# A change to a kernel

A Trainium2 kernel in raw Bass. Each change is traced through the code before it is run; then its result is given, and at the end why.

## The inputs

From the reference program:

~~~python
D_MODEL = 2048
BATCH = 1
SEQ = 256
DEPTH = 2
CHUNK = 64
EPS = 1e-6
D_POOL = D_MODEL // 2
POOL_WINDOWS = (2, 4, 8, 16)
N_POOL_GROUPS = len(POOL_WINDOWS)
POOL_GROUP = D_POOL // N_POOL_GROUPS
D_CONV = D_MODEL // 2
CONV_K = 31
D_AB_IN = D_POOL + 2 * D_CONV
D_SHORT = D_MODEL
SHORT_K = 3
D_FF = 4 * D_MODEL
N_EVEN = (DEPTH + 1) // 2
N_ODD = DEPTH // 2
DEPTH_2 = 1
N_ATT_HEADS = 8
HEAD_DIM = 128
ATT_WIDTH = N_ATT_HEADS * HEAD_DIM
MOBA_BLOCK = 256
MOBA_TOPK = 3
Q_CHUNK = 128
N_SGU_GROUPS = 8
SGU_GROUP_DIM = 128
SGU_WIDTH = N_SGU_GROUPS * SGU_GROUP_DIM
SGU_CHUNK = 128
IN_SPLITS = (ATT_WIDTH, ATT_WIDTH, ATT_WIDTH, ATT_WIDTH,
             SGU_WIDTH, SGU_WIDTH, SGU_WIDTH,
             D_MODEL, D_MODEL)
IN_WIDTH = 4 * ATT_WIDTH + 3 * SGU_WIDTH + 2 * D_MODEL
NEG_INF = -1e30
_drawn_inputs = setup_inputs
def setup_inputs(seed=0):
    out = dict(first_inputs(seed))
    for name, value in second_inputs(seed + 1).items():
        if name != "x":
            out[name + "_2"] = value
    return out
def setup_inputs(seed=0):
    import zlib
    import numpy as np
    out = dict(_drawn_inputs(seed))
    spreads = {}
    factors = {'ffn_pre_g': 2.84,
     'ffn_post_g': 3.299,
     'conv_ln_g': 4.443,
     'conv_ln_b': 5.141,
     'norm_g_2': 8.0,
     'q_norm_g_2': 30.011,
     'k_norm_g_2': 30.722,
     'sgu_norm_g_2': 27.69,
     'b_spatial_2': 5.959}
    for name, (base, spread) in spreads.items():
        noise = np.random.default_rng([zlib.crc32(name.encode()), seed]).standard_normal(out[name].shape)
        drawn = base * np.exp(spread * noise) if base else spread * noise
        out[name] = __import__('jax').numpy.asarray(drawn.astype(out[name].dtype))
    for name, factor in factors.items():
        out[name] = (out[name] * factor).astype(out[name].dtype)
    return out
~~~

## The kernel

This version passes the check below. Parts that the changes do not touch are left out, as marked.

~~~python
import numpy as np
import concourse.bass as bass
from concourse import mybir
from concourse.alu_op_type import AluOpType as ALU
from collections import namedtuple
from contextlib import ExitStack
F32 = mybir.dt.float32
F32R = mybir.dt.float32r
ACT = mybir.ActivationFunctionType
AXIS = mybir.AxisListType
P = 128
TOK = 256
NT = TOK // P
D = 2048
CH = 512
GK = CH // P
NG = D // CH
# ... lines 18 to 21 left out
D_FF = 4 * D
FF_BLOCK = 1024
NB = D_FF // FF_BLOCK
WINDOWS = (2, 4, 8, 16)
HEADS = 8
HD = 128
HPC = CH // HD
SCALE = float(HD) ** -0.5
GELU_A = 0.044715
GELU_B = 2.0 * (2.0 / np.pi) ** 0.5
W_ATT = HEADS * HD
RAW_SLOTS = 3
SPLIT_SLOTS = 6
HELD = 4
# ... lines 36 to 41 stand in the diff
ROWS = {}
_at = 0
for _name, _n in (("mix_pre0", 16), ("mix_pre1", 16), ("ffn_pre0", 16), ("ffn_pre1", 16), ("pre2", 16),
                  ("pool_scale", 8), ("conv_b", 8), ("ln_g", 8), ("ln_b", 8), ("b_spatial", 8),
# ... lines 46 to 51 left out
COL_CONV = N_ROWS
# ... lines 53 to 61 left out
def up_chunk(layer, b, j):
    return (C_M0, C_M1)[layer] + (j if b == 0 else 2 + 6 * (b - 1) + j)
def down_chunk(layer, b, n):
    return (C_M0, C_M1)[layer] + (44 + n if b == NB - 1 else 2 + 6 * b + 2 + n)
def chunk_table(t):
    table = [None] * N_CHUNKS
    def put(c, w, row0, nk, col0, buf, group0, halves, by_token=False):
        table[c] = Chunk(w, row0, nk, col0, buf, group0, halves, by_token)
    def pre(p):
# ... lines 71 to 80 left out
    for layer in range(2):
        w1, w2 = t["ffn_w1"][layer], t["ffn_w2"][layer]
        for b in range(NB):
            for j in range(2):
                put(up_chunk(layer, b, j), w1, 0, 16, b * FF_BLOCK + j * CH, "A", 0, pre(1 + 2 * layer))
            for n in range(NG):
                put(down_chunk(layer, b, n), w2, b * FF_BLOCK, 8, n * CH, "B", (2 * b) % NG,
                    lambda g, layer=layer, b=b: ("h", layer, b, g - (2 * b) % NG), b == NB - 1 and n == NG - 1)
# ... lines 89 to 131 left out
        if k >= 2 and (k % 2 == 1 or k == last[b]):
            yield b, k // 2
        if k == last[b]:
            yield b, "join"
# ... lines 136 to 142 stand in the diff
    yield from [("rows",)]
    yield from [("vg", q) for q in range(4)]
    for j in two:
        yield from [("win", j, h) for h in two] + [("mix", j, h) for h in two]
    yield from [("ln", tt, h) for tt in two for h in two]
    yield from [("silu", j, h) for j in two for h in two]
    for layer in two:
        yield from pre_fills(1 + 2 * layer)
        yield from [("h", layer, b, j, h) for b in range(NB) for j in two for h in two]
        if layer == 0:
            yield from pre_fills(2)
            for j in range(NG):
                yield from [("cu", j, h) for h in two] + [("bg", j, h) for h in two]
    yield from pre_fills(4)
    yield from [("qk", r, h) for r in range(4) for h in two]
    yield from [("ws", h) for h in two]
    for r in range(8, 14):
        for i in range(8):
            if (r, i) in ((11, 1), (13, 1)):
                yield from [("sgu", (r - 11) // 2, tt) for tt in two]
            if (r, i) == (12, 3):
                yield from [("zb", 0, h) for h in two]
            for task, h in att_tasks(r, i):
                if task == "scores":
                    yield ("sc", h)
                elif task == "turn":
                    yield ("pt", h)
                elif task == "values":
                    yield ("av", h)
                elif task == "out":
                    yield from [("ao", h, half) for half in two]
    yield from [("zb", 1, h) for h in two]
    yield from [("merged", g, h) for g in range(NG) for h in two]
class Signal:
    def __init__(self, sem, keys):
        self.sem, self.at, self.said = sem, {k: n + 1 for n, k in enumerate(keys)}, 0
    def of(self, *key):
        return self.at[key]
# ... lines 181 to 184 left out
def build(nc, t):
    ctx = ExitStack()
    with ctx:
# ... lines 188 to 191 left out
        def signal(name, keys):
            return Signal(semaphore(name), list(keys))
# ... lines 194 to 197 left out
        for first, end in zip(STAGE[:-1], STAGE[1:]):
            rest = first
            if first > 0:
                for half in range(2):
                    SEQ += [(c, 4 * half + i) for c in (first, first + 1) for i in range(4)]
                rest = first + 2
            while rest < end:
                if rest in (6, 10):
                    for half in range(2):
                        SEQ += [(c, 2 * half + i) for c in (rest, rest + 1) for i in range(2)]
                    rest += 2
                else:
                    SEQ += [(rest, i) for i in range(n_steps[rest])]
                    rest += 1
        STEPS = len(SEQ)
        POS = {step: s for s, step in enumerate(SEQ)}
        S0 = [POS[c, 0] for c in range(N_CHUNKS)] + [STEPS]
        S_END = [POS[c, n_steps[c] - 1] + 1 for c in range(N_CHUNKS)]
        STEPS_PER_LOAD = GK // STEP_K
        LOADS = STEPS // STEPS_PER_LOAD
        x = sbuf("x_res", NT * D).rearrange("p (t d) -> p t d", t=NT)
        acc_flat = sbuf("acc", NT * D)
        acc = acc_flat.rearrange("p (t d) -> p t d", t=NT)
        gain_row = sbuf("gain_row", D)
        conv_in_flat = sbuf("conv_in", 8 * (TOK + CONV_K - 1))
        conv_out_flat = sbuf("conv_out", 9 * TOK)
# ... lines 224 to 233 left out
        halves = {}
# ... lines 235 to 251 left out
        tap_slots = [prod_rows, scores_flat[:, 0:2 * TOK]]
        SPAD = SHORT_K - 1
        short_in = conv_in_flat[:, 0:GK * (TOK + SPAD)].rearrange("p (b t) -> p b t", b=GK)
        short_out = conv_out_flat[:, 0:GK * TOK].rearrange("p (b t) -> p b t", b=GK)
        q_T = acc_flat[:, 0:HEADS * TOK].rearrange("p (h t) -> p h t", h=HEADS)
        k_T = acc_flat[:, HEADS * TOK:2 * HEADS * TOK].rearrange("p (h t) -> p h t", h=HEADS)
# ... lines 258 to 263 stand in the diff
        merged = acc
        small_at, small_cols = {}, {}
        def cols(n, *key):
            if key not in small_cols:
                at = sum(small_at.values())
# ... lines 269 to 272 left out
        def par_col(name, k):
            at = (ROWS[name] if name in ROWS else name) + k
# ... lines 275 to 282 left out
        two = range(2)
# ... lines 284 to 286 left out
        def evicted_by(c):
# ... lines 288 to 291 left out
            for layer in two:
                if c in [up_chunk(layer, b, j) for b in range(NB) for j in two] + [down_chunk(layer, 0, n) for n in range(NG)]:
                    return "ACT"
                if c in [down_chunk(layer, b, n) for b in range(1, NB - 1) for n in range(NG)]:
                    return "DVE"
            if c < C_M1:
                return "DVE" if (c - C_L1) % 3 == 1 else "ACT"
            r = c - C_L2
# ... lines 300 to 308 stand in the diff
        sum_made = signal("sum_made", [(p, n, tt) for p in range(4) for n in range(NG) for tt in tiles])
        par_made = signal("par_made", [("first",)] + [("rows", b) for b in range(4)])
        hi_cast = signal("hi_cast", CAST)
        stat_made = signal("stat_made", [(p, tt) for p in range(5) for tt in tiles])
        conv_fed = signal("conv_fed", [("vg", q) for q in range(4)] + [("cu", j, h) for j in range(NG) for h in two])
        POOL_ADDS = list(pool_adds(ACT_TAPS))
# ... lines 315 to 327 left out
        lo_cast = signal("lo_cast", CAST)
        ROOTS = [("pre", 0), ("ln", 0), ("ln", 1)]
        for p in range(4):
            ROOTS += [("post", p, 0), ("post", p, 1), ("pre", p + 1)]
        ROOTS += [("qk", r) for r in range(4)] + [("vb", j) for j in two]
        total_made = signal("total_made", [k for k in ROOTS if k[0] in ("post", "qk", "vb", "ln")])
        mean_made = signal("mean_made", ROOTS)
        acc_made = signal("acc_made", [(p, n, tt) for p in range(4) for n in range(NG) for tt in tiles])
# ... lines 336 to 341 stand in the diff
        aff_made = signal("aff_made", [(j, h) for j in two for h in two])
        silu_made = signal("silu_made", [(j, h) for j in two for h in two])
        short_made = signal("short_made", [(j, k, b) for j in range(NG) for k in range(SHORT_K) for b in range(GK)])
        y_made = signal("y_made", [(j, h) for j in range(NG) for h in two])
        normed = signal("normed", [("qk", r) for r in range(4)] + [("vb", j) for j in two])
# ... lines 347 to 360 left out
        squared = signal("squared", [(l, b, j, tt) for l in two for b in range(NB) for j in two for tt in tiles])
# ... lines 362 to 372 left out
        def aux_done(key):
            kind = key[0]
            if kind == "first":
# ... lines 376 to 382 stand in the diff
            said = {"win": pooled_made, "ln": ln_made, "silu": aff_made, "bg": y_made, "qk": qk_made, "ws": ws_made,
                    "sgu": sgu_made, "sc": masked, "pt": probs_made}
            if kind in said:
                return said[kind].sem, said[kind].of(*key[1:])
# ... lines 387 to 399 left out
        def z_done(key):
            kind, rest = key[0], key[1:]
            if kind == "rows":
# ... lines 403 to 409 stand in the diff
                return aux_filled.sem, aux_filled.of("silu", 1, 1)
            if kind == "qk_tmp":
                return total_made.sem, total_made.of("qk", *rest)
            if kind == "vb_tmp":
                return total_made.sem, total_made.of("vb", *rest)
            if kind == "gelu":
                return gelu_made.sem, gelu_made.of(*rest)
            if kind == "zb_tmp":
                return zb_gated.sem, zb_gated.of(*rest, 1)
            if kind == "ga":
                return dve_took.sem, dve_took.of(C_L2 + 16 + 4 * rest[0], 1)
            return merged_added.sem, merged_added.of(*rest, 1)
        def z_slot(*key):
            return Z_N[key] % Z_SLOTS
# ... lines 424 to 442 left out
        def wait_chunk(e, c, tt):
            if chunks[c].by_token and tt == 0:
                e.wait_ge(tile0_done.sem, tile0_done.of(c))
            else:
                e.wait_ge(step_done, S_END[c])
# ... lines 448 to 455 left out
        LOADED = []
        for n in range(LOADS):
            before = LOADED[n - RAW_SLOTS] if n >= RAW_SLOTS else 0
# ... lines 459 to 461 left out
        def sync_program(e):
            def load_x(g):
                e.dma_start(x[:, :, g * CH:(g + 1) * CH], x_dram[:, :, g * CH:(g + 1) * CH]).then_inc(x_loaded[g], 16)
            def load_weights(n):
# ... lines 466 to 470 left out
                dst = w_raw[:, slot, :].rearrange("p (k c) -> p k c", k=GK)
                pieces = [(col0, CH)] if c >= 4 else [(col0, QUARTER), (col0 + D_POOL, QUARTER)]
                at_col = 0
                for col, width in pieces:
                    src = w[row:row + GK * P, col:col + width].rearrange("(k p) c -> p k c", p=P)
                    e.dma_start(dst[:, :, at_col:at_col + width], src).then_inc(raw_loaded[slot], 16)
                    at_col += width
            def load_gain(p):
                src = (t["mix_post_g"][0], t["ffn_post_g"][0], t["mix_post_g"][1], t["ffn_post_g"][1])[p]
                if p == 0:
                    e.wait_ge(aux_filled.sem, aux_filled.of("win", 1, 1))
# ... lines 482 to 513 left out
                    sem, value = z_free("ws")
# ... lines 515 to 527 left out
        def since(c, i, before):
            return POS[c, i] - S_END[before]
# ... lines 530 to 558 left out
        def step_matmuls(e, c, i, which, done):
# ... lines 560 to 562 left out
            for k in range(STEP_K):
                kt = GK * ch.group0 + i * STEP_K + k
                wh, wl = (v[:, slot, k * CH:(k + 1) * CH] for v in (w_hi, w_lo))
                for tt in which:
                    tok = slice(tt * P, (tt + 1) * P)
# ... lines 568 to 571 left out
                    ins = e.matmul(ps, hi[:, kt, tok], wh, start=False, stop=last)
# ... lines 573 to 592 left out
        def pe_program(e):
            def aux_begin(*key):
                free = aux_free(*key)
# ... lines 596 to 599 left out
            def turn(src, *key):
                for h in two:
                    view = aux_begin(*key, h).rearrange("p (k t) -> p k t", k=2)
                    for k in two:
                        for tt in tiles:
                            f = (2 * h + k) * P
                            ins = e.transpose(view[:, k, tt * P:(tt + 1) * P], src(tt, slice(f, f + P)), ident)
                    ins.then_inc(aux_filled(*key, h), 1)
            def turn_x(p, g):
# ... lines 609 to 613 left out
            def turn_tile(p, g, tt):
                e.wait_ge(x_made.sem, x_made.of(p - 1, g, tt))
                for h in two:
                    b4 = aux_begin("pre", p, g, tt, h)
                    for k in two:
                        f = g * CH + (2 * h + k) * P
                        ins = e.transpose(b4[:, k * P:(k + 1) * P], x[:, tt, f:f + P], ident)
                    ins.then_inc(aux_filled("pre", p, g, tt, h), 1)
# ... lines 622 to 642 left out
            def turn_z(slot, *key):
                turn(lambda tt, f: z[:, slot, tt, f], *key)
# ... lines 645 to 648 left out
            for c, i in matmul_steps(e, 0):
                if c == 0 and i in (0, 2, 4):
                    turn_x(0, 1 + i // 2)
                if (c, i) == (0, 5):
                    e.wait_ge(par_loaded, 16 * 13)
                    b4 = aux_begin("rows")
                    for b, n in enumerate(ROW_BLOCKS):
                        ins = e.transpose(b4[:, b * P:b * P + n], rows[0:n, b * P:(b + 1) * P], ident[0:n, 0:n])
                    ins.then_inc(aux_filled("rows"), 1)
                if 1 <= c <= 4 and i == 2:
# ... lines 659 to 661 left out
                    for k in two:
                        for tt in tiles:
                            ins = e.transpose(view[:, k, tt * P:(tt + 1) * P], z[:, z_slot("v", q), tt, k * P:(k + 1) * P], ident)
                    ins.then_inc(aux_filled("vg", q), 1)
# ... lines 666 to 669 left out
                if (c, i) == (8, 2):
                    e.wait_ge(tap_done.sem, tap_done.of(*DVE_TAPS[-1]))
                    e.wait_ge(tap_added.sem, tap_added.of(*POOL_ADDS[-1]))
                    for tt in tiles:
                        for h in two:
                            b4 = aux_begin("ln", tt, h)
                            for b in range(4):
                                ins = e.transpose(b4[:, b * P:(b + 1) * P], conv_out[:, 4 * h + b, tt * P:(tt + 1) * P], ident)
                            ins.then_inc(aux_filled("ln", tt, h), 1)
                if (c, i) in ((9, 1), (10, 0)):
                    j = c - 9
# ... lines 681 to 687 stand in the diff
                if c == C_L1 + 1 and i in (0, 2):
                    turn_x(2, 2 + i // 2)
                if part == 2 and j < NG and i == 1:
                    e.wait_ge(dve_took.sem, dve_took.of(c - 1, 1))
                    turn_z(z_slot("c", j), "cu", j)
                if part == 0 and 0 < j <= NG and i == 1:
# ... lines 694 to 700 stand in the diff
                if r == 1 and i in (0, 2):
                    turn_x(4, 2 + i // 2)
                for q in range(4):
                    if since(c, i, C_L2 + q) == 3:
                        e.wait_ge(normed.sem, normed.of("qk", q))
                        turn_z(z_slot("qk", q), "qk", q)
                if (r, i) == (5, 3):
                    e.wait_ge(ws_kept.sem, ws_kept.of())
                    raw = z_flat[z_slot("ws")].rearrange("p (g c) -> p g c", g=HEADS)
                    for h in two:
                        b4 = aux_begin("ws", h)
                        for g in range(4):
                            ins = e.transpose(b4[:, g * P:(g + 1) * P], raw[:, 4 * h + g, :], ident)
                        ins.then_inc(aux_filled("ws", h), 1)
                if (r, i) in ((11, 1), (13, 1)):
# ... lines 716 to 718 left out
                    for tt in tiles:
                        b4 = aux_begin("sgu", j, tt)
                        for k in range(HPC):
                            g = HPC * j + k
                            ins = e.matmul(b4[:, k * HD:(k + 1) * HD], ws_T[:, g, :], vg[:, tt, g * HD:(g + 1) * HD],
                                           start=True, stop=True)
                        ins.then_inc(aux_filled("sgu", j, tt), 1)
# ... lines 726 to 737 left out
        def windows(e, aux_begin, j):
# ... lines 739 to 741 left out
            for h in two:
                g = 2 * j + h
                view = aux_begin("win", j, h).rearrange("p (k t) -> p k t", k=2)
                for k in two:
                    f = slice((2 * h + k) * P, (2 * h + k + 1) * P)
                    e.matmul(view[:, k, :], z[:, u, 0, f], band0[:, g, :], start=True, stop=False)
                    ins = e.matmul(view[:, k, P:], z[:, u, 1, f], band1[:, g, :], start=False, stop=True)
                ins.then_inc(aux_filled("win", j, h), 1)
        def mix_pooled(e, aux_begin, j):
            e.wait_ge(pool_w_loaded, 16)
            pooled = z_flat[z_slot("p", j)].rearrange("p (c t) -> p c t", c=GK)
            for h in two:
                g = 2 * j + h
                view = aux_begin("mix", j, h).rearrange("p (k t) -> p k t", k=2)
                e.wait_ge(pooled_made.sem, pooled_made.of(j, h))
                for e_ in two:
                    for k in two:
# ... lines 759 to 774 stand in the diff
                e.wait_ge(qk_made.sem, qk_made.of(3, 1))
                e.matmul(ps[:, 0:TOK], q_T[:, h, P:TOK], k_T[:, h, :], start=True, stop=True)
                e.matmul(ps[:, TOK:3 * P], q_T[:, h, 0:P], k_T[:, h, 0:P], start=True,
                         stop=True).then_inc(aux_filled("sc", h), 1)
            elif task == "turn":
                b4 = aux_begin("pt", h)
                e.wait_ge(exp_made.sem, exp_made.of(h))
                for b in range(3):
                    ins = e.transpose(b4[:, b * P:(b + 1) * P], scores[:, h % 2, b * P:(b + 1) * P], ident)
                ins.then_inc(aux_filled("pt", h), 1)
# ... lines 785 to 796 left out
        def act_program(e):
            at = [0]
            def scaled(c, out, func=ACT.Copy, free=None):
                e.wait_ge(root_made.sem, root_made.of("pre", layer_of(c)))
                if free is not None:
                    sem, value = free
# ... lines 803 to 807 left out
            def to_z(c, func, *key):
                s = z_slot(*key)
                scaled(c, lambda tt: z[:, s, tt, :], func, z_free(*key))
            def hi_scaled(buf, kt, gains, *key):
# ... lines 812 to 814 left out
                e.activation(halves[buf][0][:, kt + 1, :], view[:, 1, :], ACT.Copy, scale=gains[1]).then_inc(hi_cast(*key), 1)
            def hi_x(p, g):
                for h in two:
                    kt = GK * g + 2 * h
                    hi_scaled("A", kt, [par_col(PRE_COL[p], kt + k) for k in two], "pre", p, g, h)
            def hi_tile(p, g, tt):
                for h in two:
                    b4 = aux_bank("pre", p, g, tt, h)
                    e.wait_ge(aux_filled.sem, aux_filled.of("pre", p, g, tt, h))
                    for k in two:
                        kt = GK * g + 2 * h + k
                        ins = e.activation(halves["A"][0][:, kt, tt * P:(tt + 1) * P], b4[:, k * P:(k + 1) * P],
                                           ACT.Copy, scale=par_col(PRE_COL[p], kt))
                    ins.then_inc(hi_cast("pre", p, g, tt, h), 1)
            def hi_plain(buf, group, *key):
                for h in two:
                    view = aux_bank(*key, h).rearrange("p (k t) -> p k t", k=2)
                    kt = GK * group + 2 * h
                    e.wait_ge(aux_filled.sem, aux_filled.of(*key, h))
                    e.activation(halves[buf][0][:, kt:kt + 2, :], view, ACT.Copy).then_inc(hi_cast(*key, h), 1)
            def statistics(p):
                for tt in tiles:
# ... lines 837 to 841 left out
                    e.activation(acc[:, tt, :], x[:, tt, :], ACT.Square,
                                 accum_out=cols(NT, "ss", p)[:, tt:tt + 1]).then_inc(stat_made(p, tt), 1)
            def squares(p, n, tt):
# ... lines 845 to 847 left out
            def copy_acc(c, n):
                for tt in tiles:
                    wait_chunk(e, c, tt)
                    e.activation(acc[:, tt, n * CH:(n + 1) * CH], main_bank(c, tt), ACT.Copy).then_inc(act_took(c, tt), 1)
# ... lines 852 to 861 left out
            def early(p, c, i):
# ... lines 863 to 869 left out
            e.activation(par[:, FIRST_COL:FIRST_COL + 16], aux_bank("first")[:, 0:16], ACT.Copy).then_inc(par_made("first"), 1)
# ... lines 871 to 875 left out
            for c, i in split_steps(e, 0, split_hi, at):
# ... lines 877 to 888 left out
                if (c, i) == (0, 5):
                    e.wait_ge(aux_filled.sem, aux_filled.of("rows"))
                    col = 0
                    for b, n in enumerate(ROW_BLOCKS):
                        e.activation(par[:, col:col + n], aux_bank("rows")[:, b * P:b * P + n],
                                     ACT.Copy).then_inc(par_made("rows", b), 1)
# ... lines 895 to 897 left out
                if 1 <= c <= 4 and i == 2:
# ... lines 899 to 901 left out
                    e.activation(conv_in[:, 2 * q:2 * q + 2, PAD:], aux_bank("vg", q).rearrange("p (k t) -> p k t", k=2),
                                 ACT.Copy).then_inc(conv_fed("vg", q), 1)
                if (c, i) in ((5, 1), (6, 0)):
# ... lines 905 to 908 left out
                    for h in two:
                        e.wait_ge(aux_filled.sem, aux_filled.of("win", j, h))
                        e.activation(pooled[:, 2 * h:2 * h + 2, :], aux_bank("win", j, h).rearrange("p (k t) -> p k t", k=2),
                                     ACT.Copy).then_inc(pooled_made(j, h), 1)
                if (c, i) in ((5, 2), (6, 1)):
                    j = c - 5
                    for h in two:
                        kt = 4 * j + 2 * h
                        hi_scaled("B", kt, [par_col("pool_scale", kt + k) for k in two], "mix", j, h)
                for tap in taps_at(ACT_TAPS, POS[c, i], ACT_TAP_TO):
                    act_tap(e, *tap)
                if (c, i) == (8, 2):
                    act_norm(e, 0)
                    act_norm(e, 1)
# ... lines 923 to 929 stand in the diff
                last = i == n_steps[c] - 1
                if j < NG and last and part == 0:
                    to_z(c, ACT.Copy, "c", j)
                if j < NG and last and part == 2:
                    to_z(c, ACT.Copy, "b", j)
# ... lines 935 to 939 left out
                if part == 2 and j < NG and i == 1:
                    if j == 0:
                        e.wait_ge(set_up.sem, set_up.of("spad"))
                    else:
                        e.wait_ge(short_made.sem, short_made.of(j - 1, SHORT_K - 1, GK - 1))
                    for h in two:
                        e.wait_ge(aux_filled.sem, aux_filled.of("cu", j, h))
                        e.activation(short_in[:, 2 * h:2 * h + 2, SPAD:],
                                     aux_bank("cu", j, h).rearrange("p (k t) -> p k t", k=2),
                                     ACT.Copy).then_inc(conv_fed("cu", j, h), 1)
                if part == 0 and 0 < j <= NG and i == 1:
                    for h in two:
                        kt = GK * (j - 1) + 2 * h
                        e.wait_ge(y_made.sem, y_made.of(j - 1, h))
# ... lines 954 to 960 stand in the diff
                if i == n_steps[c] - 1:
                    if r < 4:
                        to_z(c, ACT.Copy, "qk", r)
                        act_square(e, z[:, z_slot("qk", r), :, :], (act_took.sem, act_took.of(c, 1)), "qk", r)
                    elif r < 6:
                        j = r - 4
                        scaled(c, lambda tt: v_tok[:, tt, j * CH:(j + 1) * CH], ACT.Copy,
                               (gained.sem, gained.of(3, NG - 1, 1)))
# ... lines 969 to 975 stand in the diff
                    elif r in (10, 12):
                        j = (r - 10) // 2
                        act_gelu(e, r, z[:, z_slot("ub", j), :, :], z_free("ub", j))
# ... lines 979 to 986 left out
                for q in range(4):
                    if since(c, i, C_L2 + q) == 3:
                        dst, name = ((q_T, "q_g"), (k_T, "k_g"))[q // 2]
                        for h in two:
                            head = HPC * (q % 2) + 2 * h
                            e.wait_ge(aux_filled.sem, aux_filled.of("qk", q, h))
                            e.activation(dst[:, head:head + 2, :], aux_bank("qk", q, h).rearrange("p (k t) -> p k t", k=2),
                                         ACT.Copy, scale=par_col(name, 0)).then_inc(qk_made(q, h), 1)
                if (r, i) == (5, 3):
                    for h in two:
                        e.wait_ge(aux_filled.sem, aux_filled.of("ws", h))
                        e.activation(ws_flat[:, h * CH:(h + 1) * CH], aux_bank("ws", h), ACT.Copy).then_inc(ws_made(h), 1)
# ... lines 999 to 1009 left out
                for task, h in att_tasks(r, i):
                    if task == "exp":
                        for n, part in enumerate((scores[:, h % 2, TOK:3 * P], scores[:, h % 2, 0:TOK])):
                            e.wait_ge(bias_made.sem, bias_made.of(h))
                            ins = e.activation(part, part, ACT.Exp, bias=cols(2, "bias", h)[:, n:n + 1], scale=SCALE,
                                               accum_out=cols(2, "total", h)[:, n:n + 1])
                        ins.then_inc(exp_made(h), 1)
                    elif task == "turn":
# ... lines 1018 to 1020 left out
                        e.activation(probs_T[:, 0:3 * P], aux_bank("pt", h)[:, 0:3 * P], ACT.Copy).then_inc(probs_made(h), 1)
# ... lines 1022 to 1028 left out
        def act_gate(e, q):
            s = z_slot("v", q)
            e.wait_ge(root_made.sem, root_made.of("pre", 0))
            free = z_free("v", q)
            if free is not None:
                sem, value = free
# ... lines 1035 to 1039 left out
        def act_tap(e, b, k):
            src, w = conv_in[:, b, k:k + TOK], par_col(COL_CONV, 8 * k + b)
# ... lines 1042 to 1048 left out
            else:
# ... lines 1050 to 1053 left out
                ins = e.activation(tap_slots[n % TAP_SLOTS][:, (k % 2) * TOK:(k % 2 + 1) * TOK], src, ACT.Copy, scale=w)
                if k % 2 == 1 or (b, k + 1) not in ACT_TAPS:
                    ins.then_inc(tap_made(*pair), 1)
# ... lines 1057 to 1069 left out
        def act_silu(e, j):
            for h in two:
                a, sig = silu_parts(h)
                e.wait_ge(aff_made.sem, aff_made.of(j, h))
                e.activation(sig, a, ACT.Sigmoid).then_inc(sig_made(j, h), 1)
            for h in two:
# ... lines 1076 to 1082 stand in the diff
                for b in range(NB):
                    for j in two:
                        if c == up_chunk(layer, b, j) and last:
                            to_z(c, ACT.Relu, "h", layer, b, j)
                for n in range(NG):
                    if c == down_chunk(layer, 0, n) and last:
                        copy_acc(c, n)
                    if c == FINISH[p][n] and last:
                        squares(p, n, 0)
                        squares(p, n, 1)
# ... lines 1093 to 1100 stand in the diff
            e.wait_ge(sem, value)
            sem, value = ready
            e.wait_ge(sem, value)
            e.activation(z[:, z_slot(*key), :, :], src, ACT.Square).then_inc(square_made(kind, j), 1)
        def act_sigmoids(e, r, out, free):
            sem, value = free
# ... lines 1107 to 1111 left out
        def act_gelu(e, r, out, free):
            for sem, value in (free, z_free("gelu", r)):
# ... lines 1114 to 1120 left out
        def dve_program(e):
            at = [0]
# ... lines 1123 to 1125 left out
            def lo_scaled(buf, kt, gains, *key):
                hi, lo = halves[buf]
                view = aux_bank(*key).rearrange("p (k t) -> p k t", k=2)
                e.wait_ge(hi_cast.sem, hi_cast.of(*key))
                for k in two:
                    ins = e.scalar_tensor_tensor(lo[:, kt + k, :], view[:, k, :], gains[k], hi[:, kt + k, :].bitcast(F32),
                                                 ALU.mult, ALU.subtract)
                ins.then_inc(lo_cast(*key), 1)
            def lo_x(p, g):
                for h in two:
                    kt = GK * g + 2 * h
                    lo_scaled("A", kt, [par_col(PRE_COL[p], kt + k) for k in two], "pre", p, g, h)
            def lo_tile(p, g, tt):
                hi, lo = halves["A"]
                for h in two:
                    e.wait_ge(hi_cast.sem, hi_cast.of("pre", p, g, tt, h))
                    for k in two:
                        kt, tok = GK * g + 2 * h + k, slice(tt * P, (tt + 1) * P)
                        ins = e.scalar_tensor_tensor(lo[:, kt, tok], aux_bank("pre", p, g, tt, h)[:, k * P:(k + 1) * P],
                                                     par_col(PRE_COL[p], kt), hi[:, kt, tok].bitcast(F32), ALU.mult, ALU.subtract)
                    ins.then_inc(lo_cast("pre", p, g, tt, h), 1)
            def lo_plain(buf, group, *key):
                hi, lo = halves[buf]
                for h in two:
                    kt = GK * group + 2 * h
                    e.wait_ge(hi_cast.sem, hi_cast.of(*key, h))
                    e.tensor_tensor(lo[:, kt:kt + 2, :], aux_bank(*key, h).rearrange("p (k t) -> p k t", k=2),
                                    hi[:, kt:kt + 2, :].bitcast(F32), ALU.subtract).then_inc(lo_cast(*key, h), 1)
# ... lines 1154 to 1156 left out
            def finish(p, n, tt, alone=False):
# ... lines 1158 to 1162 left out
                else:
                    before = 6 + n if p == 0 else down_chunk((p - 1) // 2, NB - 2, n)
                    sem, value = taken(before, tt)
                    e.wait_ge(sem, value)
                    e.tensor_tensor(out, main_bank(c, tt), out, ALU.add).then_inc(acc_made(p, n, tt), 1)
            def settle(p, tt):
                total = cols(1, "posttotal", p, tt)
                e.wait_ge(sum_made.sem, sum_made.of(p, NG - 1, tt))
                e.reduce_sum(total, cols(NT * NG, "post", p)[:, tt * NG:(tt + 1) * NG], axis=AXIS.X).then_inc(
# ... lines 1172 to 1180 left out
            def finish_last(p, n, alone=False):
# ... lines 1182 to 1203 left out
            def early(p, c, i):
# ... lines 1205 to 1214 left out
            for c, i in split_steps(e, 0, split_lo, at):
# ... lines 1216 to 1222 left out
                if (c, i) in ((5, 2), (6, 1)):
                    j = c - 5
                    for h in two:
                        kt = 4 * j + 2 * h
# ... lines 1227 to 1229 left out
                for tap in taps_at(DVE_TAPS, POS[c, i], DVE_TAP_TO):
                    dve_tap(e, *tap)
                if (c, i) == (8, 2):
                    dve_norm(e, mean)
# ... lines 1234 to 1240 stand in the diff
                n = c - C_L1 - 12
                if j < NG and part == 1 and i == n_steps[c] - 1:
                    s = z_slot("c", j)
                    e.wait_ge(act_took.sem, act_took.of(c - 1, 1))
# ... lines 1245 to 1253 left out
                if part == 0 and 0 < j <= NG and i == 1:
                    for h in two:
                        y = short_out[:, 2 * h:2 * h + 2, :]
                        e.wait_ge(aux_filled.sem, aux_filled.of("bg", j - 1, h))
                        e.wait_ge(short_made.sem, short_made.of(j - 1, SHORT_K - 1, GK - 1))
                        e.tensor_tensor(y, aux_bank("bg", j - 1, h).rearrange("p (k t) -> p k t", k=2), y,
                                        ALU.mult).then_inc(y_made(j - 1, h), 1)
                        kt = GK * (j - 1) + 2 * h
                        e.wait_ge(hi_cast.sem, hi_cast.of("bg", j - 1, h))
# ... lines 1263 to 1269 stand in the diff
                if i == n_steps[c] - 1:
                    if r in (6, 7):
                        dve_times(e, r, lambda tt: att[:, tt, (r - 6) * CH:(r - 5) * CH])
                    if r in (11, 13):
                        s = z_slot("zb_tmp", (r - 11) // 2)
# ... lines 1275 to 1293 left out
                if r in (9, 10, 11, 13) and i == 1:
                    out = vg[:, :, (r - 9) * CH:(r - 8) * CH] if r < 11 else z[:, z_slot("ub", (r - 11) // 2), :, :]
                    e.wait_ge(sigmoid_made.sem, sigmoid_made.of("gelu", r - 1))
                    e.tensor_tensor(out, out, z[:, z_slot("gelu", r - 1), :, :], ALU.mult).then_inc(gelu_made(r - 1), 1)
# ... lines 1298 to 1322 left out
        def dve_tap(e, b, k):
# ... lines 1324 to 1335 left out
            src, w, sums = conv_in[:, b, k:k + TOK], par_col(COL_CONV, 8 * k + b), tap_sums[(k - first) % 2]
# ... lines 1337 to 1340 left out
            if k == 0:
                e.tensor_scalar(sums, src, w, par_col("conv_b", b), ALU.mult, ALU.add).then_inc(tap_done(b, k), 1)
            elif k < first + 2:
                e.tensor_scalar(sums, src, w, None, ALU.mult).then_inc(tap_done(b, k), 1)
# ... lines 1345 to 1370 left out
        def dve_silu(e, j):
            for h in two:
                a = silu_parts(h)[0]
                view = aux_bank("silu", j, h).rearrange("p (k t) -> p k t", k=2)
                e.wait_ge(aux_filled.sem, aux_filled.of("silu", j, h))
                if j > 0:
                    e.wait_ge(lo_cast.sem, lo_cast.of("silu", j - 1, h))
                for k in two:
                    b = GK * j + 2 * h + k
                    ins = e.tensor_scalar(a[:, k, :], view[:, k, :], par_col("ln_g", b), par_col("ln_b", b), ALU.mult, ALU.add)
                ins.then_inc(aff_made(j, h), 1)
# ... lines 1382 to 1384 left out
                e.tensor_tensor(a, a, sig, ALU.mult).then_inc(silu_made(j, h), 1)
            for h in two:
                kt = GK * (2 + j) + 2 * h
# ... lines 1388 to 1394 stand in the diff
                    for n in range(NG):
                        for b in range(1, NB - 1):
                            if c == down_chunk(layer, b, n):
                                for tt in tiles:
                                    out = acc[:, tt, n * CH:(n + 1) * CH]
                                    wait_chunk(e, c, tt)
                                    sem, value = taken(down_chunk(layer, b - 1, n), tt)
                                    e.wait_ge(sem, value)
                                    e.tensor_tensor(out, main_bank(c, tt), out, ALU.add).then_inc(dve_took(c, tt), 1)
                        if c == FINISH[p][n]:
                            finish_last(p, n)
# ... lines 1406 to 1416 stand in the diff
                    src, out = short_in[:, b, k:k + TOK], short_out[:, b, :]
                    w = par_col(COL_SHORT, k * (D // P) + GK * j + b)
                    if k == 0:
                        e.tensor_scalar(out, src, w, None, ALU.mult).then_inc(short_made(j, k, b), 1)
                    else:
                        e.wait_ge(short_made.sem, short_made.of(j, k - 1, b))
                        e.scalar_tensor_tensor(out, src, w, out, ALU.mult, ALU.add).then_inc(short_made(j, k, b), 1)
# ... lines 1424 to 1446 left out
        def dve_head_sums(e, mean, kind, j):
            sums = cols(NT * HPC, "headsums", kind, j)
            e.wait_ge(square_made.sem, square_made.of(kind, j))
            e.reduce_sum(sums.rearrange("p (t h) -> p t h", t=NT),
                         z[:, z_slot(kind + "_tmp", j), :, :].rearrange("p t (h c) -> p t h c", h=HPC),
                         axis=AXIS.X).then_inc(total_made(kind, j), 1)
            e.wait_ge(total_made.sem, total_made.of(kind, j))
            mean(sums, HD, kind, j)
        def dve_head_scale(e, src, kind, j):
            factors = cols(NT * HPC, "root", kind, j)
            e.wait_ge(root_made.sem, root_made.of(kind, j))
            for tt in tiles:
                v3 = src[:, tt, :].rearrange("p (h c) -> p h c", h=HPC)
                f3 = factors[:, tt * HPC:(tt + 1) * HPC].unsqueeze(2).to_broadcast([P, HPC, HD])
                ins = e.tensor_tensor(v3, v3, f3, ALU.mult)
            ins.then_inc(normed(kind, j), 1)
        def dve_sgu(e, j):
            u = z_slot("ub", j)
            e.wait_ge(gelu_made.sem, gelu_made.of(10 + 2 * j))
            for tt in tiles:
                b4 = aux_bank("sgu", j, tt)
                e.wait_ge(aux_filled.sem, aux_filled.of("sgu", j, tt))
                for k in range(HPC):
                    o = z[:, u, tt, k * HD:(k + 1) * HD]
                    ins = e.scalar_tensor_tensor(o, b4[:, k * HD:(k + 1) * HD], par_col("b_spatial", HPC * j + k), o,
                                                 ALU.add, ALU.mult)
                ins.then_inc(sgu_made(j, tt), 1)
# ... lines 1474 to 1498 left out
        def pool_program(e):
# ... lines 1500 to 1532 left out
            for g, w in enumerate(WINDOWS):
                for v, width, edge in ((band0[:, g, :], TOK, True), (band1[:, g, :], P, False)):
                    ins = e.memset(v, 1.0 / w)
# ... lines 1536 to 1561 left out
            e.wait_ge(lo_cast.sem, lo_cast.of("silu", 1, 1))
# ... lines 1563 to 1648 left out
~~~

## The check

Each version is built for the chip and then run in the instruction-level simulator with its race detector on. The run must end, and the outputs must be finite and agree with the reference within bounds. A version can fail by a data race, a semaphore race, a deadlock, NaN or inf, wrong values, a read of memory that it has not written, or a refusal by the build. The simulator fills memory that was never written with NaN and refuses most reads of bytes that still belong to an earlier tile.

## Change 1, to the kernel above

~~~diff
--- before.py
+++ after.py
@@ -36,6 +36,7 @@
 AUX_BANKS = 4
 Z_SLOTS = 3
 TAP_SLOTS = 2
+TURN_STEPS = 8
 STEP_K = 2
 AHEAD = 3
 SCRATCH = 1024
@@ -136,7 +137,7 @@
 def pre_fills(p):
     return [("pre", p, g, tt, h) for tt in range(NT) for g in range(2) for h in range(2)] + \
            [("pre", p, g, h) for g in range(2, NG) for h in range(2)]
-def aux_order():
+def turn_order():
     two = range(2)
     yield from [("first",)]
     yield from [("pre", 0, g, h) for g in range(NG) for h in two]
@@ -258,6 +259,7 @@
         v_tok = gain_row.rearrange("p (t c) -> p t c", t=NT)
         att = conv_out_flat[:, 0:NT * W_ATT].rearrange("p (t c) -> p t c", t=NT)
         vg = conv_in_flat[:, 0:NT * W_ATT].rearrange("p (t c) -> p t c", t=NT)
+        h_T = conv_out_flat[:, 0:GK * TOK].rearrange("p (k t) -> p k t", k=GK)
         ws_T = ws_flat.rearrange("p (g c) -> p g c", g=HEADS)
         scores = scores_flat.rearrange("p (s c) -> p s c", s=2)
         probs_T = prod_rows
@@ -300,9 +302,9 @@
             if r < 14:
                 return "DVE" if r in (6, 7, 11, 13) else "ACT"
             return "ACT" if r < 30 and (r - 14) % 4 < 2 else "DVE"
-        aux = list(aux_order())
+        aux = [key for key in turn_order() if key[0] != "h"]
         AUX_N = {k: n for n, k in enumerate(aux)}
-        CAST = [k for k in aux if k[0] in ("pre", "mix", "silu", "h", "bg", "ao", "zb", "merged")]
+        CAST = [k for k in turn_order() if k[0] in ("pre", "mix", "silu", "h", "bg", "ao", "zb", "merged")]
         tile0_done = signal("tile0_done", [(c,) for c in by_token])
         aux_filled = signal("aux_filled", aux)
         act_took = signal("act_took", [(c, tt) for c in range(N_CHUNKS) if evicted_by(c) == "ACT" for tt in tiles])
@@ -336,6 +338,7 @@
         x_made = signal("x_made", [(p, g, tt) for p in range(4) for gs in ((0, 1), (2, 3)) for g, tt in
                                    ([(g, tt) for tt in tiles for g in gs] if 0 in gs else [(g, tt) for g in gs for tt in tiles])])
         tap_done = signal("tap_done", DVE_TAPS)
+        turned = signal("turned", [(l, b, j) for l in two for b in range(NB) for j in two])
         ln_bias = signal("ln_bias", [(tt,) for tt in tiles])
         ln_stats = signal("ln_stats", [(tt, h) for tt in tiles for h in two])
         ln_made = signal("ln_made", [(tt, h) for tt in tiles for h in two])
@@ -376,7 +379,7 @@
                 return par_made.sem, par_made.of("first")
             if kind == "rows":
                 return par_made.sem, par_made.of("rows", 3)
-            if kind in ("pre", "mix", "h", "ao", "zb", "merged"):
+            if kind in ("pre", "mix", "ao", "zb", "merged"):
                 return lo_cast.sem, lo_cast.of(*key)
             if kind in ("vg", "cu"):
                 return conv_fed.sem, conv_fed.of(*key)
@@ -403,7 +406,9 @@
                 return aux_filled.sem, aux_filled.of("rows")
             if kind == "v":
                 return aux_filled.sem, aux_filled.of("vg", *rest)
-            by_pe = {"u": "win", "p": "mix", "c": "cu", "b": "bg", "qk": "qk", "ub": "zb", "h": "h", "ws": "ws"}
+            by_pe = {"u": "win", "p": "mix", "c": "cu", "b": "bg", "qk": "qk", "ub": "zb", "ws": "ws"}
+            if kind == "h":
+                return turned.sem, turned.of(*rest)
             if kind in by_pe:
                 return aux_filled.sem, aux_filled.of(by_pe[kind], *rest, 1)
             if kind == "n":
@@ -681,7 +686,7 @@
                     e.wait_ge(ln_made.sem, ln_made.of(1, j))
                     turn(lambda tt, f: z_flat[z_slot("n", tt)][:, j * CH + f.start:j * CH + f.stop], "silu", j)
             boundary(1)
-            pe_mlp(e, turn_x, turn_z, 0)
+            pe_mlp(e, turn_x, 0)
             boundary(2)
             for c, i in matmul_steps(e, 2):
                 j, part = divmod(c - C_L1, 3)
@@ -694,7 +699,7 @@
                     e.wait_ge(act_took.sem, act_took.of(c - 1, 1))
                     turn_z(z_slot("b", j - 1), "bg", j - 1)
             boundary(3)
-            pe_mlp(e, turn_x, turn_z, 1)
+            pe_mlp(e, turn_x, 1)
             boundary(4)
             for c, i in matmul_steps(e, 4):
                 r = c - C_L2
@@ -759,16 +764,11 @@
                         ins = e.matmul(view[:, e_, :], pool_w[:, g, k, e_ * P:(e_ + 1) * P], pooled[:, 2 * h + k, :],
                                        start=k == 0, stop=k == 1)
                 ins.then_inc(aux_filled("mix", j, h), 1)
-        def pe_mlp(e, turn_x, turn_z, layer):
+        def pe_mlp(e, turn_x, layer):
             p = 1 + 2 * layer
             for c, i in matmul_steps(e, p):
                 if c == up_chunk(layer, 0, 1) and i in (0, 2):
                     turn_x(p, 2 + i // 2)
-                for b in range(NB):
-                    for j in two:
-                        if since(c, i, up_chunk(layer, b, j)) == 1:
-                            e.wait_ge(squared.sem, squared.of(layer, b, j, 1))
-                            turn_z(z_slot("h", layer, b, j), "h", layer, b, j)
         def pe_attention(e, aux_begin, turn, task, h):
             if task == "scores":
                 ps = aux_begin("sc", h)
@@ -923,7 +923,7 @@
                 if (c, i) in ((9, 1), (10, 0)):
                     act_silu(e, c - 9)
             boundary(1)
-            act_mlp(e, at, to_z, hi_plain, copy_acc, squares, early, 0)
+            act_mlp(e, at, to_z, copy_acc, squares, early, 0)
             boundary(2)
             for c, i in split_steps(e, 2, split_hi, at):
                 j, part = divmod(c - C_L1, 3)
@@ -954,7 +954,7 @@
                         e.activation(halves["B"][0][:, kt:kt + 2, :], short_out[:, 2 * h:2 * h + 2, :],
                                      ACT.Copy).then_inc(hi_cast("bg", j - 1, h), 1)
             boundary(3)
-            act_mlp(e, at, to_z, hi_plain, copy_acc, squares, early, 1)
+            act_mlp(e, at, to_z, copy_acc, squares, early, 1)
             boundary(4)
             for c, i in split_steps(e, 4, split_hi, at):
                 r = c - C_L2
@@ -969,7 +969,7 @@
                     elif r < 8:
                         j = r - 6
                         act_sigmoids(e, r, lambda tt: att[:, tt, j * CH:(j + 1) * CH],
-                                     (lo_cast.sem, lo_cast.of("bg", NG - 1, 1)))
+                                     (lo_cast.sem, lo_cast.of("h", 1, NB - 1, 1, 1)))
                     elif r < 10:
                         j = r - 8
                         act_gelu(e, r, vg[:, :, j * CH:(j + 1) * CH], (short_made.sem, short_made.of(NG - 1, SHORT_K - 1, GK - 1)))
@@ -1076,7 +1076,7 @@
                 kt = GK * (2 + j) + 2 * h
                 e.wait_ge(silu_made.sem, silu_made.of(j, h))
                 e.activation(halves["B"][0][:, kt:kt + 2, :], silu_parts(h)[0], ACT.Copy).then_inc(hi_cast("silu", j, h), 1)
-        def act_mlp(e, at, to_z, hi_plain, copy_acc, squares, early, layer):
+        def act_mlp(e, at, to_z, copy_acc, squares, early, layer):
             p = 1 + 2 * layer
             for c, i in split_steps(e, p, split_hi, at):
                 last = i == n_steps[c] - 1
@@ -1093,8 +1093,12 @@
                 early(p, c, i)
                 for b in range(NB):
                     for j in two:
-                        if since(c, i, up_chunk(layer, b, j)) == 1:
-                            hi_plain("B", (2 * b + j) % NG, "h", layer, b, j)
+                        if since(c, i, up_chunk(layer, b, j)) == TURN_STEPS:
+                            e.wait_ge(turned.sem, turned.of(layer, b, j))
+                            for h in two:
+                                kt = GK * ((2 * b + j) % NG) + 2 * h
+                                e.activation(halves["B"][0][:, kt:kt + 2, :], h_T[:, 2 * h:2 * h + 2, :],
+                                             ACT.Copy).then_inc(hi_cast("h", layer, b, j, h), 1)
         def act_square(e, src, ready, kind, j):
             key = (kind + "_tmp", j)
             sem, value = z_free(*key)
@@ -1234,7 +1238,7 @@
                 if (c, i) in ((9, 1), (10, 0)):
                     dve_silu(e, c - 9)
             boundary(1)
-            dve_mlp(e, at, lo_plain, finish_last, early, 0)
+            dve_mlp(e, at, finish_last, early, 0)
             boundary(2)
             for c, i in split_steps(e, 2, split_lo, at):
                 j, part = divmod(c - C_L1, 3)
@@ -1263,7 +1267,7 @@
                         e.tensor_tensor(halves["B"][1][:, kt:kt + 2, :], y, halves["B"][0][:, kt:kt + 2, :].bitcast(F32),
                                         ALU.subtract).then_inc(lo_cast("bg", j - 1, h), 1)
             boundary(3, True)
-            dve_mlp(e, at, lo_plain, finish_last, early, 1)
+            dve_mlp(e, at, finish_last, early, 1)
             boundary(4)
             for c, i in split_steps(e, 4, split_lo, at):
                 r = c - C_L2
@@ -1388,7 +1392,22 @@
                 e.wait_ge(hi_cast.sem, hi_cast.of("silu", j, h))
                 e.tensor_tensor(halves["B"][1][:, kt:kt + 2, :], silu_parts(h)[0], halves["B"][0][:, kt:kt + 2, :].bitcast(F32),
                                 ALU.subtract).then_inc(lo_cast("silu", j, h), 1)
-        def dve_mlp(e, at, lo_plain, finish_last, early, layer):
+        def turn_hidden(e, layer, b, j, n):
+            s = z_slot("h", layer, b, j)
+            quarters = [divmod(m, 4) for m in range(16 * n // TURN_STEPS, 16 * (n + 1) // TURN_STEPS)]
+            if n == 0:
+                e.wait_ge(squared.sem, squared.of(layer, b, j, 1))
+                if (b, j) != (0, 0):
+                    before = (b, j - 1) if j > 0 else (b - 1, 1)
+                    e.wait_ge(lo_cast.sem, lo_cast.of("h", layer, *before, 1))
+            for q, r in quarters:
+                tok, feat = slice(32 * q, 32 * q + 32), slice(32 * r, 32 * r + 32)
+                src = z[tok, s, :, :].rearrange("p t (k c) -> p t k c", k=GK)[:, :, :, feat]
+                dst = h_T[feat, :, :].rearrange("p k (t c) -> p t k c", t=NT)[:, :, :, tok]
+                ins = e.transpose(dst, src)
+            if n == TURN_STEPS - 1:
+                ins.then_inc(turned(layer, b, j), 1)
+        def dve_mlp(e, at, finish_last, early, layer):
             p = 1 + 2 * layer
             for c, i in split_steps(e, p, split_lo, at):
                 if i == n_steps[c] - 1:
@@ -1406,11 +1425,18 @@
                 early(p, c, i)
                 for b in range(NB):
                     for j in two:
-                        if since(c, i, up_chunk(layer, b, j)) == 1:
-                            lo_plain("B", (2 * b + j) % NG, "h", layer, b, j)
+                        n = since(c, i, up_chunk(layer, b, j))
+                        if 0 <= n < TURN_STEPS:
+                            turn_hidden(e, layer, b, j, n)
+                        if n == TURN_STEPS:
+                            for h in two:
+                                kt = GK * ((2 * b + j) % NG) + 2 * h
+                                e.wait_ge(hi_cast.sem, hi_cast.of("h", layer, b, j, h))
+                                e.tensor_tensor(halves["B"][1][:, kt:kt + 2, :], h_T[:, 2 * h:2 * h + 2, :],
+                                                halves["B"][0][:, kt:kt + 2, :].bitcast(F32),
+                                                ALU.subtract).then_inc(lo_cast("h", layer, b, j, h), 1)
         def short_conv(e, j):
-            if j > 0:
-                e.wait_ge(lo_cast.sem, lo_cast.of("bg", j - 1, 1))
+            e.wait_ge(lo_cast.sem, lo_cast.of("bg", j - 1, 1) if j > 0 else lo_cast.of("h", 0, NB - 1, 1, 1))
             e.wait_ge(conv_fed.sem, conv_fed.of("cu", j, 1))
             for k in range(SHORT_K):
                 for b in range(GK):
~~~

### Trace

1. Hunks, in order.
   - Constant `TURN_STEPS = 8` is added.
   - `aux_order` is renamed `turn_order`.
   - `h_T` is a view of `conv_out_flat[:, 0:1024]`, shape [128, 4, 256].
   - `aux` drops the "h" keys. `CAST` keeps them, so `hi_cast` and `lo_cast` still count them.
   - Semaphore `turned` is new, with keys (l, b, j).
   - `aux_done` loses "h". `z_done` frees an "h" slot on `turned`.
   - `pe_mlp` loses the hidden turns and their wait on `squared`. Its two calls change.
   - `act_mlp`'s calls change. `act_sigmoids` for r in (6, 7) now waits on `lo_cast.of("h", 1, NB - 1, 1, 1)`.
   - The ACT cast of h reads `h_T` at since == 8, after `turned`.
   - `dve_mlp`'s calls change. `turn_hidden` does 16 DVE 32×32-block transposes over 8 steps, from z to `h_T`.
   - The DVE low cast of h moves to since == 8 and reads `h_T`.
   - `short_conv` for j = 0 now waits on `lo_cast.of("h", 0, NB - 1, 1, 1)`.

2. Geometry of the transposes. For n = 0, `quarters` is m = 0, 1; for n = 7 it is m = 14, 15. All 16 (q, r) pairs occur once. `src` is z[32q.., s, t, k, 32r..], shape [32, 2, 4, 32]. `dst` is h_T[32r.., t, k, 32q..], also [32, 2, 4, 32]. Token t·128 + 32q + c goes to column t·128 + 32q + c, and feature k·128 + 32r + c goes to partition 32r + c of block k. The old `turn` placed features the same way: `f = (2 * h + k) * P`. The Trainium skill's page "VectorE: DVE Perf Modes" gives the DVE transpose as 32×32 blocks from SBUF to SBUF, and each op here moves such blocks. Each has one SBUF input, so the hang that needs two SBUF inputs in different quadrants has no A here. Values are right.

3. Who holds `conv_out_flat` before the first write of `h_T`? It holds conv_out, and possibly the silu parts, whose definition is left out. The first transpose waits on `squared.of(0, 0, 0, 1)`. The engine that increments it is in left-out lines. `pool_program` does hold `e.wait_ge(lo_cast.sem, lo_cast.of("silu", 1, 1))`, but the printed lines do not place it ahead of the squaring. In any case the DVE's own silu low cast waits for the ACT's high cast, and it comes earlier in DVE program order. No fault is shown here.

4. Counts. `CAST` keeps its former order: pre(p), then all h of the layer, then pre(p+1). The last h cast of a layer is 8 steps after chunk offset 39. Down chunks take 4 steps (8 k-tiles, STEP_K 2), so it falls at the start of offset 42, ahead of the final down chunks 44..47. The `early` body is left out. `PE` no longer calls `aux_begin` for h, and `aux` has no h keys, so both lists agree.

5. Positions in an MLP stage. Up chunks have 16 k-tiles, so 8 steps. `SEQ` treats the first two chunks of each stage with first > 0 specially: `for half in range(2): SEQ += [(c, 4 * half + i) for c in (first, first + 1) for i in range(4)]`. Is `up_chunk(0, 0, 0)` = C_M0 such a first chunk? The `STAGE` line is left out. However, `pe_mlp` runs `matmul_steps(e, p)` right after `boundary(1)`, and it feeds x groups 2 and 3 at `c == up_chunk(layer, 0, 1) and i in (0, 2)`. That only makes sense if chunk C_M0+1 steps 0..3 run before C_M0 steps 4..7, which need those groups. So the interleave applies.
   With B the stage start:
   - C_M0 steps 0..3 are at B..B+3.
   - C_M0+1 steps 0..3 are at B+4..B+7.
   - C_M0 steps 4..7 are at B+8..B+11.
   - C_M0+1 steps 4..7 are at B+12..B+15.
   - C_M0+2 starts at B+16.

   Hence S_END is B+12 for up(0, 0) and B+16 for up(0, 1): 4 apart, not 8.

6. A middle trip first, for spacing. up(2, 0) and up(2, 1) are plain, 8 steps apart. When since for j = 0 is 8, since for j = 1 is 0, in the same iteration. The loop runs j = 0 first, so the low casts with `then_inc(lo_cast("h", layer, b, j, h), 1)` are issued, then `turn_hidden(.., 1, 0)` waits for them. The wait is met. From up(0, 1), S_END B+16, to up(1, 0), S_END B+24, the gap is also 8, and b = 0 is visited before b = 1. From up(b, 1) to up(b+1, 0) with four down chunks between, the gap is 24. All these close.

7. The first pair by hand on DVE, layer 0:
   - B+12..B+15: n = 0..3 for (0, 0). `squared.of(0, 0, 0, 1)` is waited, and m = 0..7 are turned.
   - B+16: for j = 0, n = 4, so m = 8, 9. For j = 1, n = 0, and `if (b, j) != (0, 0)` is true. `before = (b, j - 1)` = (0, 0), so `e.wait_ge(lo_cast.sem, lo_cast.of("h", layer, *before, 1))` waits for h(0, 0, 0) half 1.
   - Who makes that count? Only DVE does, in the branch `if n == TURN_STEPS` for (0, 0), which is since == 8, at B+20.

   The waiting instruction sits in the DVE stream at B+16, four steps ahead of the incrementing one.

8. Could other `lo_cast` increments satisfy it? `lo_cast` is incremented on DVE in `CAST` order, and `of` gives the key's index + 1. Before B+16 only keys ahead of ("h", 0, 0, 0, 0) have been counted. The value needed is two higher, for halves 0 and 1. Every printed `lo_cast` increment is on DVE, so nothing elsewhere can raise it.

9. Could the high cast release it? ACT at B+20 waits on `turned.of(0, 0, 0)`, which is issued at n = 7, B+19, also behind the blocked wait. The Trainium skill's TensorE page calls ACT and DVE strict FIFO, so neither later transposes nor casts overtake the wait. DVE stops, ACT stops at `turned`, and PE's down chunks never receive their halves. Each waits for ever.

10. Remaining places. `act_sigmoids` waits for a later `lo_cast` key than before, which covers "bg" too. `short_conv` with j = 0 waits for layer 0's last h low cast, in an earlier DVE stage, so it closes. High halves of group (2b + j) % 4 were last read by down(b-2), which precedes up(b) in `SEQ`, and the cast is later than before.

11. Weighing. The geometry, shapes and counts hold. The certain fault is the DVE wait at step B+16 of the first MLP stage on its own increment at B+20, caused by an S_END distance of 4 between the first two chunks against `TURN_STEPS` = 8. It holds on every schedule and comes before any output. The forecast is a deadlock.

Verdict before the run: it deadlocks (chance of passing: 3 in 100).

### Result

The version deadlocked.

~~~text
DeadlockException: Deadlock detected!
simulate(): machine quiescent with 31 timeline(s) still parked — deadlock:
  core 0 I-11090: parked on SemWait { wait: SyncWait { sync_type: semaphore, id: 104, ant_name: Some("lo_made"), wait_mode: sem_ge_imm, wait_value: Some(101), wait_reg: None }, receive_overhead_ns: 12 }
  core 0 I-1722: parked on SemWait { wait: SyncWait { sync_type: semaphore, id: 142, ant_name: Some("turned"), wait_mode: sem_ge_imm, wait_value: Some(1), wait_reg: None }, receive_overhead_ns: 8 }
  core 0 I-197: parked on SemWait { wait: SyncWait { sync_type: semaphore, id: 104, ant_name: Some("lo_made"), wait_mode: sem_ge_imm, wait_value: Some(102), wait_reg: None }, receive_overhead_ns: 0 }
  core 0 I-5389: parked on SemWait { wait: SyncWait { sync_type: semaphore, id: 136, ant_name: Some("lo_cast"), wait_mode: sem_ge_imm, wait_value: Some(30), wait_reg: None }, receive_overhead_ns: 7 }
[cut]
~~~

## Trying a fix

Steps 7 to 9 found it: the wait for `lo_cast` 30 is key ("h", 0, 0, 0, 1), 28 casts preceding that pair, and the wait for `turned` 1 is the ACT's. A repair must finish the first turn within its four-step gap, in both layers.

~~~diff
--- before.py
+++ after.py
@@ -531,4 +531,6 @@
             e.wait_ge(out_made.sem, out_made.of(C_L2 + 30 + n, tt))
             e.dma_start(out_dram[:, tt, n * CH:(n + 1) * CH], x[:, tt, n * CH:(n + 1) * CH]).then_inc(out_written, 16)
+        def turn_steps(b, j):
+            return TURN_STEPS // 2 if (b, j) == (0, 0) else TURN_STEPS
         def since(c, i, before):
             return POS[c, i] - S_END[before]
@@ -1094,5 +1096,5 @@
                 for b in range(NB):
                     for j in two:
-                        if since(c, i, up_chunk(layer, b, j)) == TURN_STEPS:
+                        if since(c, i, up_chunk(layer, b, j)) == turn_steps(b, j):
                             e.wait_ge(turned.sem, turned.of(layer, b, j))
                             for h in two:
@@ -1395,5 +1397,6 @@
         def turn_hidden(e, layer, b, j, n):
             s = z_slot("h", layer, b, j)
-            quarters = [divmod(m, 4) for m in range(16 * n // TURN_STEPS, 16 * (n + 1) // TURN_STEPS)]
+            steps = turn_steps(b, j)
+            quarters = [divmod(m, 4) for m in range(16 * n // steps, 16 * (n + 1) // steps)]
             if n == 0:
                 e.wait_ge(squared.sem, squared.of(layer, b, j, 1))
@@ -1406,5 +1409,5 @@
                 dst = h_T[feat, :, :].rearrange("p k (t c) -> p t k c", t=NT)[:, :, :, tok]
                 ins = e.transpose(dst, src)
-            if n == TURN_STEPS - 1:
+            if n == steps - 1:
                 ins.then_inc(turned(layer, b, j), 1)
         def dve_mlp(e, at, finish_last, early, layer):
@@ -1427,7 +1430,7 @@
                     for j in two:
                         n = since(c, i, up_chunk(layer, b, j))
-                        if 0 <= n < TURN_STEPS:
+                        if 0 <= n < turn_steps(b, j):
                             turn_hidden(e, layer, b, j, n)
-                        if n == TURN_STEPS:
+                        if n == turn_steps(b, j):
                             for h in two:
                                 kt = GK * ((2 * b + j) % NG) + 2 * h
~~~

Pair (0, 0) turns four blocks in each of B+12 to B+15, and both casts move to B+16, visited before pair (0, 1) begins its turn. Pair (0, 1) casts at B+24, just ahead of (1, 0). All 16 blocks, the `CAST` order and the single `turned` increment remain. No space is added. The risk is a race or wrong values behind the deadlock, in left-out users of `conv_out_flat` or in the four-dimensional block transposes. Chance of passing: 80 in 100.

The patched version passed the check.

The run confirms that the first pair's turn and casts fit the four-step gap; the patched version was not run on a chip. The patch cures the fault and adds no wait. It gives up the eight-step spread for pair (0, 0), now four blocks a step, and names that pair instead of using `S_END`. "A repair must finish the first turn within its four-step gap" is too strong: a turn of pair (0, 1) that starts at B+20 and takes four steps, or a second buffer, could also serve.

## Why change 1 failed

The rule comes from the code: an in-order stream must not wait for a count that only its own later instruction makes. Before the change PE turned h into the `aux` banks, and DVE made each low cast at `since` 1, ahead of the next pair's turn even with the two ends 4 apart. A chip would hang too (not run): the Trainium skill's TensorE page gives DVE a strict FIFO queue.

The trace in hindsight. Steps 5, 7, 8 and 9 decided it, and they hold. Step 5 inferred the interleave although `STAGE` is left out; the result and the pass of the patched version support it. Step 3 stayed partly open on who squares; the pass shows that no fault the check can see lies there, and the same goes for the geometry of step 2. Step 9's remark on down chunks holds, though the `lo_made` waits suggest an earlier stop on weight halves.

To carry over. When work tied to a chunk's end is spread over several steps and each piece waits for the previous one's last step, recompute the distance between consecutive chunk ends where chunks interleave, and compare it with the spread.
